# A change to a kernel

A Trainium2 kernel in Tile. Each change is traced through the code before it is run; then its result is given, and at the end why.

## The inputs

From the reference program:

~~~python
D_MODEL = 1024
BATCH = 1
SEQ = 512
DEPTH = 1
CHUNK = 64
EPS = 1e-6
ATT_HEADS = 16
ATT_KV_HEADS = 2
HEAD_DIM = 64
ATT_GROUP = ATT_HEADS // ATT_KV_HEADS
ATT_WIDTH = ATT_HEADS * HEAD_DIM
KV_WIDTH = ATT_KV_HEADS * HEAD_DIM
WINDOW = 128
WINDOW_CHUNKS = WINDOW // CHUNK
KEY_BLOCK = (WINDOW_CHUNKS + 1) * CHUNK
ROPE_DIM = HEAD_DIM // 4
ROPE_THETA = 500000.0
SG_BLOCK = 128
SG_GROUPS = 8
SG_WIDTH = 1024
SG_GROUP_WIDTH = SG_WIDTH // SG_GROUPS
N_BRANCHES = 2
IN_SIZES = [ATT_WIDTH, KV_WIDTH, KV_WIDTH, ATT_WIDTH,
            SG_WIDTH, SG_WIDTH, SG_WIDTH,
            N_BRANCHES * D_MODEL]
IN_WIDTH = int(sum(IN_SIZES))
IN_SPLITS = [int(s) for s in np.cumsum(IN_SIZES)[:-1]]
N_META = 16
D_MIX = D_MODEL
D_POOL = D_MIX // 4
POOL_WINDOWS = (2, 4, 8, 16)
POOL_GROUPS = len(POOL_WINDOWS)
POOL_GW = D_POOL // POOL_GROUPS
D_CONV = D_MIX // 4
CONV_K = 31
D_RNN = D_MIX - D_POOL - D_CONV
RG_HEADS = 8
RG_HD = D_RNN // RG_HEADS
RG_CONV_K = 4
RG_C = 8.0
def setup_inputs(seed=0):
    out = dict(first_inputs(seed))
    for name, value in second_inputs(seed + 1).items():
        if name != "x":
            out[name + "_2"] = value
    return out
def setup_inputs(seed=0):
    import zlib
    import numpy as np
    out = dict(_drawn_inputs(seed))
    spreads = {}
    factors = {'b_merge': 23.925,
     'att_sinks': 48.332,
     'sg_ln_g': 8.0,
     'sg_ln_b': 40.453,
     'convb_dw_b_2': 5.869,
     'convb_ln_g_2': 3.67,
     'convb_ln_b_2': 8.0,
     'rg_b_a_2': 62.499,
     'rg_b_x_2': 42.084,
     'sg_b': 3.02}
    for name, (base, spread) in spreads.items():
        noise = np.random.default_rng([zlib.crc32(name.encode()), seed]).standard_normal(out[name].shape)
        drawn = base * np.exp(spread * noise) if base else spread * noise
        out[name] = __import__('jax').numpy.asarray(drawn.astype(out[name].dtype))
    for name, factor in factors.items():
        out[name] = (out[name] * factor).astype(out[name].dtype)
    return out
~~~

## The kernel

This version passes the check below. Parts that the changes do not touch are left out, as marked.

~~~python
from collections import deque
from contextlib import ExitStack
import numpy as np
import concourse.bass as bass
import concourse.tile as tile
from concourse import mybir
from concourse.masks import make_identity
from concourse._compat import with_exitstack
F32 = mybir.dt.float32
F32R = mybir.dt.float32r
AF = mybir.ActivationFunctionType
ALU = mybir.AluOpType
# ... lines 13 to 15 left out
S = 512
D = 1024
NM = 16
T2 = S + NM
NEG = -1e30
C_BM, C_PS, C_DW, C_DB, C_LG, C_LB, C_RW, C_RB, C_BA, C_BX, C_LAM, C_N = (
    0, 16, 18, 80, 82, 84, 86, 102, 106, 110, 114, 118)
class Weights:
    def __init__(self, nc, pool, chunks):
        self.nc, self.pool, self.chunks = nc, pool, chunks
        self.raw_free = deque(["r0", "r1"])
        self.sets = deque([(pool, "w0"), (pool, "w1")])
        self.raw = {}
        self.ready = {}
        self.retired = set()
        self.lows = deque()
        self.n_dma = self.n_split = self.n_get = 0
    def load(self, most=9):
        while self.n_dma < len(self.chunks) and self.raw_free and self.n_dma < most + self.n_get:
            ap, a, b = self.chunks[self.n_dma]
            tag = self.raw_free.popleft()
# ... lines 37 to 40 left out
    def split(self):
        nc = self.nc
        _, a, b = self.chunks[self.n_split]
        raw, rtag = self.raw.pop(self.n_split)
        pool, tag = self.sets.popleft()
        t = pool.tile([128, 2, a, b], F32R, tag=tag, name="wsp")
        h = a // 2
        parts = (slice(0, h), slice(h, a))
        for s in parts:
            nc.scalar.activation(out=t[:, 0, s, :], in_=raw[:, s, :], func=AF.Copy)
        def low():
            for s in parts:
                nc.vector.tensor_tensor(out=t[:, 1, s, :], in0=raw[:, s, :],
                                        in1=t[:, 0, s, :].bitcast(F32), op=ALU.subtract)
            self.raw_free.append(rtag)
        self.lows.append(low)
        self.ready[self.n_split] = (t, (pool, tag))
        self.n_split += 1
    def flush(self):
        while self.lows:
            self.lows.popleft()()
# ... lines 62 to 66 left out
    def get(self):
        while self.n_split <= self.n_get:
            self.flush()
            self.load()
            self.split()
        self.flush()
        i = self.n_get
        self.n_get += 1
        t, key = self.ready.pop(i)
        return t, key
    def release(self, key):
        if key[1] not in self.retired:
            self.sets.append(key)
    def lend(self, tag):
        self.retired.discard(tag)
        self.sets.append((self.pool, tag))
    def retire(self, tag):
        self.retired.add(tag)
        self.sets = deque(k for k in self.sets if k[1] != tag)
@with_exitstack
def two_blocks_kernel(ctx: ExitStack, tc: tile.TileContext, d, out):
    nc = tc.nc
    ctx.enter_context(tc.manual_schedule())
    cp = ctx.enter_context(tc.tile_pool(name="cp", bufs=1))
    sp = ctx.enter_context(tc.tile_pool(name="sp", bufs=1))
    gbp = ctx.enter_context(tc.tile_pool(name="gbp", bufs=2))
    pp = ctx.enter_context(tc.tile_pool(name="pp", bufs=2))
    tfp = ctx.enter_context(tc.tile_pool(name="tfp", bufs=2))
    trp = ctx.enter_context(tc.tile_pool(name="trp", bufs=1))
    sm = ctx.enter_context(tc.tile_pool(name="sm", bufs=4))
    pm = ctx.enter_context(tc.tile_pool(name="pm", bufs=4, space=PSUM))
    pt = ctx.enter_context(tc.tile_pool(name="pt", bufs=2, space=PSUM))
    def slot(i, shape, dt, name):
        return sp.tile(shape, dt, tag=f"S{i}", name=name)
    def bank(shape=(128, 512)):
        return pm.tile(list(shape), F32, tag="mm", name="mm")
# ... lines 103 to 112 stand in the diff
    def ca(w, c, r=0):
        return (w[r:r + 1024, c:c + 256].rearrange("(k p) n -> p k n", p=128), 8, 256)
    def cb(w, c, r=0):
        return [(w[r + 512 * h:r + 512 * h + 512, c:c + 512].rearrange("(k p) n -> p k n", p=128), 4, 512)
                for h in range(2)]
    chunks = [ca(w_in, 1024), ca(w_in, 0), ca(w_in, 2304)]
    chunks += [ca(w_in, 256), ca(w_in, 2560), ca(w_in, 512), ca(w_in, 2816), ca(w_in, 768), ca(w_in, 3072)]
    chunks += cb(w_in, 3328) + cb(w_in, 3840)
    chunks += [ca(w_in, 4352 + 256 * i) for i in range(4)]
    chunks += [ca(w_in, 1280 + 256 * i) for i in range(4)]
    chunks += [ca(w_in, 5376 + 256 * i) for i in range(8)]
# ... lines 124 to 132 stand in the diff
        return cb(d["w_down_2"], 0, 1024 * q) + cb(d["w_down_2"], 512, 1024 * q)
    chunks += c_up(0) + c_up(1) + c_dn(0) + c_up(2) + c_dn(1) + c_up(3) + c_dn(2) + c_dn(3)
    W = Weights(nc, sp, chunks)
    pending = []
    now = [0]
    auto = [True]
    def later(fn, n=1, prio=1):
        pending.append((now[0] + n, prio, len(pending), fn))
    def tick():
        now[0] += 1
        due = sorted((e for e in pending if e[0] <= now[0]), key=lambda e: (e[0], e[1], e[2]))
        for e in due:
# ... lines 145 to 158 stand in the diff
        load(out=xt[:, t, :], in_=d["x"][t * 128:(t + 1) * 128, :])
    ident = cp.tile([128, 128], F32, name="ident")
    make_identity(nc, ident)
    cols = cp.tile([128, C_N], F32, name="cols")
    cs = gbp.tile([128, 2, 512], F32, tag="gb", name="cs")
    permf = tfp.tile([128, 512], F32, tag="tf", name="permf")
    maskf = pp.tile([128, 1024], F32, tag="p", name="maskf")
    ind = cp.tile([128, 128], F32, name="ind")
    sink = cp.tile([128, 16], F32, name="sink")
    load(out=permf[:, 0:128], in_=d["perm"])
    load(out=cs, in_=d["rope"].rearrange("a p n -> p a n"))
    load(out=maskf[64:66, :], in_=d["maskk"])
    load(out=ind[64:66, :], in_=d["ind"])
    load(out=sink, in_=d["att_sinks"].partition_broadcast(128))
    W.load()
    load(out=cols, in_=d["cols"])
    nsink = cp.tile([128, 16], F32, name="nsink")
    nh = cp.tile([128, 1], F32, name="nh")
    nc.gpsimd.memset(nh, -0.5)
    perm = cp.tile([128, 128], F32R, name="perm")
    def rstd_of(ss, n, scale=1.0 / D):
        ms = sm.tile([128, 1], F32, tag="ms", name="ms")
        nc.gpsimd.tensor_scalar(out=ms[:n], in0=ss, scalar1=scale, scalar2=EPS, op0=ALU.mult, op1=ALU.add)
        rs = sm.tile([128, 1], F32, tag="rs", name="rs")
        nc.gpsimd.tensor_tensor(out=rs[:n], in0=ms[:n], in1=nh[:n], op=ALU.pow)
        return rs
    def rms(x, n, g, dst, junk):
        ss = sm.tile([128, 1], F32, tag="ss", name="ss")
        act(out=junk, in_=x, func=AF.Square, accum_out=ss[:n])
        rs = rstd_of(ss[:n], n)
        stt(out=dst, in0=x, scalar=rs[:n], in1=g[:n], op0=ALU.mult, op1=ALU.mult)
    def tr8(nat, n, hi, lo, c0):
        t2 = bank2([128, 8, 128])
        for k in range(8):
            nc.tensor.transpose(t2[:, k, 0:n], nat[0:n, k * 128:(k + 1) * 128], ident[0:n, 0:n])
        act(out=hi[:, :, c0:c0 + n], in_=t2[:, :, 0:n], func=AF.Copy)
        tt(out=lo[:, :, c0:c0 + n], in0=t2[:, :, 0:n], in1=f32(hi[:, :, c0:c0 + n]), op=ALU.subtract)
    def split2(hi, lo, src, scale=None):
        if scale is None:
            act(out=hi, in_=src, func=AF.Copy)
            tt(out=lo, in0=src, in1=f32(hi), op=ALU.subtract)
        else:
            act(out=hi, in_=src, func=AF.Copy, scale=scale)
            stt(out=lo, in0=src, scalar=scale, in1=f32(hi), op0=ALU.mult, op1=ALU.subtract)
    def mmT(parts, w, m, xh, xl, nk=8, mid=True):
        c = slice(m * 128, m * 128 + 128)
        for k in range(nk):
            for ps, s in parts:
                mm(ps, w[:, 0, k, c], xh[:, k, s], start=(k == 0), stop=False)
                mm(ps, w[:, 0, k, c], xl[:, k, s], start=False, stop=False)
            if mid and k == nk * 3 // 4 - 1:
                tick()
        for k in range(nk):
            for ps, s in parts:
                mm(ps, w[:, 1, k, c], xh[:, k, s], start=False, stop=(k == nk - 1))
    def mmN(ps, w, k0, xh, xl, t, start, stop, nk=4, kk=None):
        c = slice(t * 128, t * 128 + 128)
        ks = list(range(nk)) if kk is None else kk
        for i, k in enumerate(ks):
            mm(ps, xh[:, k0 + k, c], w[:, 0, k, :], start=start and i == 0, stop=False)
            mm(ps, xl[:, k0 + k, c], w[:, 0, k, :], start=False, stop=False)
            mm(ps, xh[:, k0 + k, c], w[:, 1, k, :], start=False, stop=stop and i == len(ks) - 1)
    full = slice(0, 512)
    hT = slot(0, [128, 8, 512], F32R, "hTh"), slot(1, [128, 8, 512], F32R, "hTl")
    def h_norm(t):
        rms(xt[:, t, :], 128, g1, xt[:, t, :], slot(3, [128, 1024], F32, "junk"))
    def h_tr(t):
        tr8(xt[:, t, :], 128, hT[0], hT[1], t * 128)
# ... lines 227 to 235 left out
    ts(out=nsink, in0=sink, scalar1=-1.0, scalar2=None, op0=ALU.mult)
    kt = slot(4, [128, 4096], F32R, "kt")
# ... lines 238 to 240 left out
    vt = slot(7, [128, 4096], F32R, "vt")
# ... lines 242 to 250 left out
    aT = slot(2, [128, 8, 512], F32, "aT")
    uT = slot(3, [128, 8, 512], F32, "uT")
    hs = {}
    hst = [slot(5 + i, [128, 4, 2, 512], F32R, "hs") for i in range(2)]
# ... lines 255 to 257 left out
    def rope(ps, done):
        qh = trp.tile([128, T2], F32R, tag="qh", name="qh")
        ql = trp.tile([128, T2], F32R, tag="ql", name="ql")
        t1 = tfp.tile([128, 512], F32, tag="tf", name="t1")
        act(out=qh[:, full], in_=ps, func=AF.Copy)
        tt(out=t1, in0=ps, in1=cs[:, 0, :], op=ALU.mult)
        tt(out=ql[:, full], in0=ps, in1=f32(qh[:, full]), op=ALU.subtract)
        def rot():
            p2 = bank()
            mm(p2, perm, qh[:, full], start=True, stop=False)
            mm(p2, perm, ql[:, full], start=False, stop=True)
            tt(out=p2, in0=p2, in1=cs[:, 1, :], op=ALU.mult)
            tt(out=t1, in0=t1, in1=p2, op=ALU.add)
            later(lambda: done(t1), 1, 2)
        later(rot, 2, 2)
    def k_done(t1):
        for g in range(2):
            src = t1[g * 64:g * 64 + 64, :]
            act(out=KS[g * 64:g * 64 + 64, g, :], in_=src, func=AF.Copy)
            if g == 0:
                act(out=KS[64:128, 0, :], in_=src, func=AF.Copy)
            act(out=KH[0:64, g, 1:4, 0:128], in_=src[:, 0:384].rearrange("p (m k) -> p m k", m=3), func=AF.Copy)
            act(out=KH[0:64, g, 1:4, 128:256], in_=src[:, 128:512].rearrange("p (m k) -> p m k", m=3), func=AF.Copy)
# ... lines 281 to 286 left out
    def q_done(j):
        Q, jj = divmod(j, 2)
        def f(t1):
            h = hs[Q] = hst[Q % 2]
            for par in range(2):
                s = 2 * jj + par
                src = t1[par * 64:par * 64 + 64, :]
                act(out=h[0:64, s, :, :], in_=src.unsqueeze(1).to_broadcast([64, 2, 512]), func=AF.Copy)
                if par:
                    act(out=h[64:128, s, 1, :], in_=src, func=AF.Copy)
            def low():
                for par in range(2):
                    s = 2 * jj + par
                    r = slice(par * 64, par * 64 + 64)
                    tt(out=h[64:128, s, 1, :], in0=t1[r, :], in1=f32(h[r, s, 1, :]), op=ALU.subtract)
            later(low, 1, 2)
        return f
    def v_tile(ps):
        t1 = tfp.tile([128, 512], F32, tag="tf", name="vT")
        act(out=t1, in_=ps, func=AF.Copy)
        def f():
            p2 = bank([128, 4, 2, 64])
            for m in range(4):
                nc.tensor.transpose(p2[:, m, :, :].rearrange("p g c -> p (g c)"),
                                    t1[:, m * 128:m * 128 + 128], ident)
            split2(VP[:, 0, :, :, 64:128], VP[:, 1, :, :, 64:128], p2)
        later(f, 2)
    def score(Q, m):
        g, h = Q // 2, hs[Q]
        q = slice(m * 128, m * 128 + 128)
        k0 = max(m - 1, 0)
# ... lines 318 to 324 left out
        stt(out=neg, in0=mx, scalar=-0.125, in1=nsink[:, 4 * Q:4 * Q + 4], op0=ALU.mult, op1=ALU.min)
        dsk = sm.tile([128, 4], F32, tag="dsk", name="dsk")
        tt(out=dsk, in0=sink[:, 4 * Q:4 * Q + 4], in1=neg, op=ALU.add)
# ... lines 328 to 338 left out
        tt(out=den, in0=den, in1=es, op=ALU.add)
# ... lines 340 to 344 left out
    def probT(Q, m, p):
        nb = 2 if m else 1
        t2 = bank2([128, 2, 512])
# ... lines 348 to 358 left out
    def pv(Q, m):
        g = Q // 2
        k0 = max(m - 1, 0)
        nb = 2 if m else 1
        ps = bank()[:, 0:256]
# ... lines 364 to 374 left out
    halves = (slice(0, 256), slice(256, 512))
    def projT(w, m, hv=False):
        ps = bank()
# ... lines 378 to 393 left out
        ps = projT(cur["w"][0], j % 2)
# ... lines 395 to 397 left out
    w, key = W.get()
# ... lines 399 to 419 left out
    ts(out=nl, in0=lam, scalar1=-1.0, scalar2=None, op0=ALU.mult)
    tt(out=e_, in0=lam, in1=nl, op=ALU.max)
    ts(out=spl, in0=nl, scalar1=0.0, scalar2=None, op0=ALU.max)
# ... lines 423 to 447 left out
        (w0, k0), (w1, k1) = vp["w"]
        ps = bank()
# ... lines 450 to 459 left out
    fill = Uq[2:4] + Uu[2:4] + Uq[4:6] + Uu[4:6] + Uq[6:8] + Uu[6:8] + Uv
# ... lines 461 to 470 left out
    gA = gbp.tile([128, 1024], F32, tag="gb", name="gA")
    nc.sync.dma_start(out=gA, in_=d["sg_ln_g"].partition_broadcast(128))
    gB = gbp.tile([128, 1024], F32, tag="gb", name="gB")
# ... lines 474 to 477 left out
    def ln(t):
        st = sm.tile([128, 2, 6], F32, tag="st", name="st")
        for h in range(2):
            nc.vector.bn_stats(out=st[:, h, :], in_=vg[:, t, h * 512:h * 512 + 512])
        mv = sm.tile([128, 2], F32, tag="mv", name="mv")
        nc.vector.bn_aggr(out=mv, in_=st)
        rs = rstd_of(mv[:, 1:2], 128, 1.0)
        stt(out=vg[:, t, :], in0=vg[:, t, :], scalar=mv[:, 0:1], in1=gA, op0=ALU.subtract, op1=ALU.mult)
        stt(out=vg[:, t, :], in0=vg[:, t, :], scalar=rs, in1=gB, op0=ALU.mult, op1=ALU.add)
    w0, k0 = W.get()
# ... lines 488 to 498 left out
        later(lambda t=t: ln(t))
# ... lines 500 to 506 left out
    def sg_wT():
        t2 = bank2([128, 8, 128])
        for g in range(8):
            nc.tensor.transpose(t2[:, g, :], swn[:, g, :], ident)
        act(out=swT[0:64, :, :], in_=t2[0:64, :, :], func=AF.Copy)
        act(out=swT[64:128, :, 64:128], in_=t2[64:128, :, 64:128], func=AF.Copy)
        nc.gpsimd.memset(swT[64:128, :, 0:64], 0.0)
    later(sg_wT, 2)
    for m in range(8):
        act(out=uT[:, m, :], in_=uT[:, m, :], func=AF.Gelu)
    for m in range(8):
        if m % 2 == 0:
            w, key = W.get()
        ps = projT(w, m % 2)
        z = tfp.tile([128, 512], F32, tag="tf", name="zs")
        act(out=z, in_=ps, func=AF.Silu)
        tt(out=uT[:, m, :], in0=uT[:, m, :], in1=z, op=ALU.mult)
        if m % 2:
            W.release(key)
        tick()
    def mix(g):
        ps = bank()
        for n in range(4):
            mm(ps[:, n * 128:n * 128 + 128], vg[:, n, g * 128:g * 128 + 128], swT[:, g, :],
               start=True, stop=True)
        t1 = tfp.tile([128, 512], F32, tag="tf", name="mx")
        tt(out=t1.rearrange("p (n i) -> p n i", n=4), in0=ps.rearrange("p (n i) -> p n i", n=4),
           in1=sgb[:, g, :].unsqueeze(1).to_broadcast([128, 4, 128]), op=ALU.add)
        tt(out=uT[:, g, :], in0=uT[:, g, :], in1=t1, op=ALU.mult)
    ah = slot(4, [128, 8, 512], F32R, "ah")
    al = slot(6, [128, 8, 512], F32R, "al")
    for m in range(8):
        if m % 2 == 0:
            w, key = W.get()
        ps = projT(w, m % 2)
        z = tfp.tile([128, 512], F32, tag="tf", name="za")
        act(out=z, in_=ps, func=AF.Silu)
        tt(out=aT[:, m, :], in0=aT[:, m, :], in1=z, op=ALU.mult)
        split2(ah[:, m, :], al[:, m, :], aT[:, m, :])
        if m % 2:
            W.release(key)
        mix(m)
        tick()
    gT = slot(7, [128, 8, 512], F32, "ga"), slot(5, [128, 8, 512], F32, "gs")
    for m in range(16):
        if m % 2 == 0:
            w, key = W.get()
        ps = projT(w, m % 2)
        act(out=gT[m // 8][:, m % 8, :], in_=ps, func=AF.Sigmoid, bias=cols[:, C_BM + m:C_BM + m + 1])
        if m % 2:
            W.release(key)
        tick()
    sh = slot(0, [128, 8, 512], F32R, "sh")
    sl = slot(1, [128, 8, 512], F32R, "sl")
    h = slot(2, [128, 4, 1024], F32, "h")
    nc.sync.dma_start(out=h, in_=d["x"].rearrange("(t p) n -> p t n", p=128))
    for m in range(8):
        if m % 2 == 0:
            w, key = W.get()
        ps = bank()
        mmT([(ps, full)], w, m % 2, ah, al)
        tt(out=gT[0][:, m, :], in0=gT[0][:, m, :], in1=ps, op=ALU.mult)
        split2(sh[:, m, :], sl[:, m, :], uT[:, m, :])
        if m % 2:
            W.release(key)
        tick()
    gA = gbp.tile([128, 1024], F32, tag="gb", name="gF")
    nc.sync.dma_start(out=gA, in_=d["final_g"].partition_broadcast(128))
    gB = gbp.tile([128, 1024], F32, tag="gb", name="gM")
    nc.sync.dma_start(out=gB, in_=d["mix_norm_g_2"].partition_broadcast(128))
    W.lend("S3")
    yh = slot(4, [128, 8, 512], F32R, "yh")
    yl = slot(6, [128, 8, 512], F32R, "yl")
    for m in range(8):
        if m % 2 == 0:
            w, key = W.get()
        ps = bank()
        mmT([(ps, full)], w, m % 2, sh, sl)
        y = tfp.tile([128, 512], F32, tag="tf", name="y")
        tt(out=y, in0=gT[1][:, m, :], in1=ps, op=ALU.mult)
        tt(out=y, in0=gT[0][:, m, :], in1=y, op=ALU.add)
        split2(yh[:, m, :], yl[:, m, :], y)
        if m % 2:
            W.release(key)
        tick()
    rt = slot(5, [128, 4096], F32, "rawsm")
    sw = slot(7, [128, 2, 1792], F32R, "sw")
# ... lines 594 to 596 left out
    for nm, c0, nt in (("rg_w_a_2", 512, 4), ("rg_w_x_2", 1024, 4), ("pool_w_2", 1536, 2)):
        wv = d[nm].rearrange("(t e) c d -> e c t d", e=2)
        dst = rt[:, c0:c0 + nt * 128].rearrange("p (t n) -> p t n", t=nt)
        for e in range(2):
            nc.sync.dma_start(out=dst[e * 64:e * 64 + 64, :, e * 64:e * 64 + 64], in_=wv[e])
    mt = rt[:, 2048:3072]
    nc.sync.dma_start(out=mt[0:NM, :], in_=d["meta_tokens_2"])
    rt2 = rt[:, 3072:4096]
    def two_phase(xh, xl, evict):
        pss = []
        w0, k0 = W.get()
        for t in range(4):
            pss.append(bank())
            mmN(pss[t], w0, 0, xh, xl, t, True, False)
            tick()
        W.release(k0)
        w1, k1 = W.get()
        for t in range(4):
            mmN(pss[t], w1, 4, xh, xl, t, False, True)
            evict(t, 0, pss[t])
            tick()
        W.release(k1)
        w0, k0 = W.get()
        w1, k1 = W.get()
        for t in range(4):
            ps = bank()
            mmN(ps, w0, 0, xh, xl, t, True, False)
            tick()
            mmN(ps, w1, 4, xh, xl, t, False, True)
            evict(t, 1, ps)
            if t == 3:
                W.release(k0)
                W.release(k1)
# ... lines 630 to 637 stand in the diff
    later(meta, 4)
    def ev_o(t, half, ps):
        c = slice(half * 512, half * 512 + 512)
        tt(out=h[:, t, c], in0=h[:, t, c], in1=ps, op=ALU.add)
        if half:
            ht = h[:, t, :]
            s1 = sm.tile([128, 1], F32, tag="ss", name="s1")
            s2 = sm.tile([128, 1], F32, tag="s2", name="s2")
            act(out=rt2, in_=ht, func=AF.Square, accum_out=s1)
            tt(out=ht, in0=ht, in1=gA, op=ALU.mult)
            act(out=rt2, in_=ht, func=AF.Square, accum_out=s2)
            r1_ = rstd_of(s1, 128)
            nc.gpsimd.tensor_scalar(out=s2, in0=s2, scalar1=r1_, scalar2=r1_, op0=ALU.mult, op1=ALU.mult)
            r2_ = rstd_of(s2, 128)
            rr = sm.tile([128, 1], F32, tag="rr", name="rr")
            nc.gpsimd.tensor_tensor(out=rr, in0=r1_, in1=r2_, op=ALU.mult)
            def fin():
                nat = pp.tile([128, 1024], F32, tag="p", name="nat")
# ... lines 656 to 662 stand in the diff
    A = slice(0, NM + 256)
    B = slice(NM + 256, T2)
    R = slice(NM, T2)
    cv = slot(5, [128, 3392], F32, "cv")
    glu = cv[:, 0:1088].rearrange("p (j n) -> p j n", j=2)
# ... lines 668 to 675 stand in the diff
        if k == 0:
# ... lines 677 to 689 stand in the diff
        return t2
    wg = W.get(), W.get()
    for s in (A, B):
        n = s.stop - s.start
        for i in range(4):
            ps = bank()[:, 0:n]
            m = i % 2
            mmT([(ps, s)], wg[i // 2][0], m, u2[0], u2[1], mid=False)
            if i < 2:
# ... lines 699 to 706 stand in the diff
    cxt = slot(4, [128, 3200], F32, "cxt")
    cx = cxt[:, 0:2128].rearrange("p (j n) -> p j n", j=4)
    ppl = cxt[:, 2128:3184].rearrange("p (j n) -> p j n", j=2)
# ... lines 710 to 715 stand in the diff
        t2 = proj2(w, j % 2)
        for i, s in ((0, A), (1, B)):
            n = s.stop - s.start
# ... lines 719 to 773 stand in the diff
        cg.append(c)
        for m in range(2):
# ... lines 776 to 834 stand in the diff
            o = t2[:, hf, :]
            n = slice(hf * 512, hf * 512 + 512)
            for k in range(2):
# ... lines 838 to 931 stand in the diff
        fT[q] = tuple(slot(i, [128, 8, 512], F32R, "f") for i in fslots[q])
        fh, fl = fT[q]
        def fin(m, ps):
            r = tfp.tile([128, 512], F32, tag="tf", name="r")
            act(out=r, in_=ps, func=AF.Relu)
            act(out=fh[:, m, :], in_=r, func=AF.Square)
            tt(out=r, in0=r, in1=r, op=ALU.mult)
            tt(out=fl[:, m, :], in0=r, in1=f32(fh[:, m, :]), op=ALU.subtract)
        m = 0
        if q == 0:
            ws = [W.get(), W.get()]
            pss = [bank() for _ in range(4)]
            for s in halves:
                for i in range(4):
                    mmT([(pss[i][:, s], s)], ws[i // 2][0], i % 2, u3[0], u3[1], mid=False)
                    if s is halves[1]:
                        fin(i, pss[i])
                    tick()
            for _, key in ws:
                W.release(key)
            m = 4
        while m < 8:
            if m % 2 == 0:
                w, key = W.get()
            ps = bank()
            mmT([(ps, full)], w, m % 2, u3[0], u3[1])
            fin(m, ps)
            if m % 2:
                W.release(key)
            tick()
            m += 1
    def down(q):
        fh, fl = fT.pop(q)
        def ev(t, half, ps):
            c = slice(half * 512, half * 512 + 512)
            tt(out=h[:, t, c], in0=h[:, t, c], in1=ps, op=ALU.add)
            if q == 3 and half:
                nat = pp.tile([128, 1024], F32, tag="p", name="nat")
                rms(h[:, t, :], 128, gB, h[:, t, :], nat)
# ... lines 971 to 1017 left out
_WHOLE = ["x", "norm_g", "w_in", "att_sinks", "sg_w", "sg_b", "sg_ln_g", "sg_ln_b", "w_att_out", "w_sg_out",
          "w_o", "w_in_2", "pool_w_2", "convb_pw_w_2", "rg_w_a_2", "rg_w_x_2", "w_out_2", "mix_norm_g_2",
          "mlp_norm_g_2", "w_up_2", "w_down_2"]
_PLAIN = ["final_g", "meta_tokens_2", "final_norm_g_2"]
def kernel(**inputs):
# ... lines 1023 to 1028 left out
    arrays["cols"] = _cols(a)
# ... lines 1030 to 1032 left out
    for n, v in arrays.items():
        v = np.ascontiguousarray(v)
        feed[f"in_{n}_dram"] = v
        d[n] = nc.dram_tensor(f"in_{n}_dram", v.shape, mybir.dt.from_np(v.dtype), kind="ExternalInput").ap()
# ... lines 1037 to 1041 left out
~~~

## The check

Each version is built for the chip and then run in the instruction-level simulator with its race detector on. The run must end, and the outputs must be finite and agree with the reference within bounds. A version can fail by a data race, a semaphore race, a deadlock, NaN or inf, wrong values, a read of memory that it has not written, or a refusal by the build. The simulator fills memory that was never written with NaN and refuses most reads of bytes that still belong to an earlier tile. Tile gives a tile its slot at its first write; tiles of one tag take their slots in the order in which the code first writes them, while other ready work may be reordered; a deadlock over slots is found when the kernel is built.

## Change 1, to the kernel above

~~~diff
--- before.py
+++ after.py
@@ -103,10 +103,25 @@
     def bank2(shape):
         return pt.tile(list(shape), F32, tag="t2", name="t2")
     act = nc.scalar.activation
-    tt = nc.vector.tensor_tensor
-    ts = nc.vector.tensor_scalar
-    stt = nc.vector.scalar_tensor_tensor
-    mm = nc.tensor.matmul
+    est = {"pe": 0.0, "dve": 0.0}
+    fillers = []
+    def vec(f):
+        def g(**k):
+            n = 1
+            for x in k["out"].shape[1:]:
+                n *= x
+            est["dve"] = max(est["dve"], est["pe"]) + 60 + 1.04 * n
+            return f(**k)
+        return g
+    tt = vec(nc.vector.tensor_tensor)
+    ts = vec(nc.vector.tensor_scalar)
+    stt = vec(nc.vector.scalar_tensor_tensor)
+    def mm(out, lhsT, rhs, start, stop):
+        n = 1
+        for x in rhs.shape[1:]:
+            n *= x
+        est["pe"] += n * 0.42 + 1
+        nc.tensor.matmul(out, lhsT, rhs, start=start, stop=stop)
     def f32(ap):
         return ap.bitcast(F32)
     w_in, w_in2 = d["w_in"], d["w_in_2"]
@@ -124,9 +139,9 @@
     chunks += [ca(d["w_att_out"], 256 * i) for i in range(4)]
     chunks += [ca(d["w_sg_out"], 256 * i) for i in range(4)]
     chunks += cb(d["w_o"], 0) + cb(d["w_o"], 512)
-    chunks += [ca(w_in2, c) for c in (512, 256, 1280, 1536, 768, 1024, 0)]
+    chunks += [ca(w_in2, c) for c in (512, 256, 1280, 1536, 0, 768, 1024)]
     chunks += [(d["w_out_2"][r:r + 256, :].rearrange("(k p) n -> p k n", p=128), 2, 1024)
-               for r in (512, 768, 0, 256)]
+               for r in (0, 512, 768, 256)]
     def c_up(q):
         return [ca(d["w_up_2"], 1024 * q + 256 * i) for i in range(4)]
     def c_dn(q):
@@ -145,14 +160,17 @@
             pending.remove(e)
         for e in due:
             e[3]()
+        est["dve"] += 2300 * len(W.lows)
         W.flush()
+        for f in fillers:
+            f()
         if auto[0]:
             W.pump()
     load = nc.sync.dma_start
     xt = slot(2, [128, 4, 1024], F32, "xt")
     for t in range(2):
         load(out=xt[:, t, :], in_=d["x"][t * 128:(t + 1) * 128, :])
-    g1 = gbp.tile([128, 1024], F32, tag="gb", name="g1")
+    g1 = gbp.tile([128, 1056], F32, tag="gb", name="g1")[:, 0:1024]
     load(out=g1, in_=d["norm_g"].partition_broadcast(128))
     W.load(1)
     for t in range(2, 4):
@@ -630,8 +648,8 @@
             tick()
     u2 = slot(0, [128, 8, T2], F32R, "u2h"), slot(1, [128, 8, T2], F32R, "u2l")
     natm = pp.tile([128, 1024], F32, tag="p", name="natm")
+    rms(mt[0:NM, :], NM, gB, natm[0:NM, :], rt2[0:NM, :])
     def meta():
-        rms(mt[0:NM, :], NM, gB, natm[0:NM, :], rt2[0:NM, :])
         tr8(natm, NM, u2[0], u2[1], 0)
         act(out=sw[:, 0, :], in_=rt[:, 0:1792], func=AF.Copy)
         tt(out=sw[:, 1, :], in0=rt[:, 0:1792], in1=f32(sw[:, 0, :]), op=ALU.subtract)
@@ -656,7 +674,7 @@
                 stt(out=nat, in0=ht, scalar=rr, in1=gB, op0=ALU.mult, op1=ALU.mult)
                 ts(out=ht, in0=ht, scalar1=r1_, scalar2=None, op0=ALU.mult)
                 later(lambda: tr8(nat, 128, u2[0], u2[1], NM + t * 128), 2)
-            later(fin)
+            later(fin, 2)
     two_phase(yh, yl, ev_o)
     W.retire("S3")
     W.retire("S3")
@@ -668,8 +686,10 @@
     acc = cv[:, 1088:2112].rearrange("p (j n) -> p j n", j=2)
     sg = cv[:, 2112:3168].rearrange("p (j n) -> p j n", j=2)
     nc.gpsimd.memset(glu[:, :, 0:16], 0.0)
-    taps = deque()
-    def tap(j, hf, k):
+    taps = deque((j, hf, k) for hf in range(2) for j in range(2) for k in range(31))
+    ready = [0]
+    def tap():
+        j, hf, k = taps.popleft()
         src = glu[:, j, 2 + k + hf * 256:2 + k + hf * 256 + 256]
         dst = acc[:, j, halves[hf]]
         wk = cols[:, C_DW + 31 * j + k:C_DW + 31 * j + k + 1]
@@ -677,13 +697,11 @@
             ts(out=dst, in0=src, scalar1=wk, scalar2=cols[:, C_DB + j:C_DB + j + 1], op0=ALU.mult, op1=ALU.add)
         else:
             stt(out=dst, in0=src, scalar=wk, in1=dst, op0=ALU.mult, op1=ALU.add)
-    for hf in range(2):
-        for j in range(2):
-            for k in range(31):
-                taps.append((j, hf, k))
-    def conv(n):
-        for _ in range(min(n, len(taps))):
-            tap(*taps.popleft())
+    def fill():
+        while taps and len(taps) > 124 - ready[0] and est["dve"] < est["pe"] + 2600:
+            tap()
+    fillers.append(fill)
+    est["dve"] = est["pe"]
     def proj2(w, m):
         t2 = bank2([128, 2, 512])
         mmT([(t2[:, 0, 0:272], A), (t2[:, 1, 0:256], B)], w, m, u2[0], u2[1])
@@ -699,8 +717,7 @@
                 act(out=sg[:, m, s], in_=ps, func=AF.Sigmoid)
             else:
                 tt(out=glu[:, m, 16 + s.start:16 + s.stop], in0=ps, in1=sg[:, m, s], op=ALU.mult)
-            if s is B:
-                conv(6)
+                ready[0] += 31
             tick()
     for _, key in wg:
         W.release(key)
@@ -710,6 +727,33 @@
     nc.gpsimd.memset(cx[:, :, 0:4], 0.0)
     r0 = slot(6, [128, 2, 4, T2], F32, "r0")
     xc, ra = r0[:, 0], r0[:, 1]
+    xs = {}
+    r1 = {}
+    def conv4(j):
+        for k in range(3):
+            stt(out=xc[:, j, :], in0=cx[:, j, 1 + k:1 + k + T2],
+                scalar=cols[:, C_RW + 4 * j + k:C_RW + 4 * j + k + 1], in1=xc[:, j, :],
+                op0=ALU.mult, op1=ALU.add)
+    def g_hi(j):
+        if j in (1, 2):
+            t = gbp.tile([128, 2, T2], F32R, tag="gb", name="xs")
+            xs[j] = t[:, 0, :], t[:, 1, :]
+        else:
+            xs[j] = (trp.tile([128, T2], F32R, tag="qh", name="xh"), trp.tile([128, T2], F32R, tag="ql", name="xl"))
+        act(out=xs[j][0], in_=xc[:, j, :], func=AF.Copy)
+    def g_lo(j):
+        tt(out=xs[j][1], in0=xc[:, j, :], in1=f32(xs[j][0]), op=ALU.subtract)
+    def g_mm(j):
+        xh, xl = xs.pop(j)
+        for c0, cb_, dst in ((512, C_BA, ra), (1024, C_BX, r1["ri"])):
+            c = slice(c0 + j * 128, c0 + j * 128 + 128)
+            t2 = bank2([128, 2, 512])
+            for i, s in ((0, A), (1, B)):
+                ps = t2[:, i, 0:s.stop - s.start]
+                mm(ps, sw[:, 0, c], xh[:, s], start=True, stop=False)
+                mm(ps, sw[:, 0, c], xl[:, s], start=False, stop=False)
+                mm(ps, sw[:, 1, c], xh[:, s], start=False, stop=True)
+                act(out=dst[:, j, s], in_=ps, func=AF.Sigmoid, bias=cols[:, cb_ + j:cb_ + j + 1])
     for j in range(4):
         if j % 2 == 0:
             w, key = W.get()
@@ -719,55 +763,100 @@
             act(out=cx[:, j, 4 + s.start:4 + s.stop], in_=t2[:, i, 0:n], func=AF.Copy)
             act(out=xc[:, j, s], in_=t2[:, i, 0:n], func=AF.Identity,
                 scale=cols[:, C_RW + 4 * j + 3:C_RW + 4 * j + 4], bias=cols[:, C_RB + j:C_RB + j + 1])
-        conv(7)
-        for k in range(3):
-            stt(out=xc[:, j, :], in0=cx[:, j, 1 + k:1 + k + T2],
-                scalar=cols[:, C_RW + 4 * j + k:C_RW + 4 * j + k + 1], in1=xc[:, j, :],
-                op0=ALU.mult, op1=ALU.add)
+        later(lambda j=j: conv4(j), 2)
+        later(lambda j=j: g_hi(j), 3 if j < 3 else 4)
+        later(lambda j=j: g_lo(j), 4 if j < 3 else 5)
+        later(lambda j=j: g_mm(j), (8, 7, 6, 6)[j])
         if j % 2:
             W.release(key)
         tick()
-    r1 = slot(3, [128, 2, 4, T2], F32, "r1")
-    ri, rm = r1[:, 0], r1[:, 1]
-    def g_split(j):
-        xh = trp.tile([128, T2], F32R, tag="qh", name="xh")
-        xl = trp.tile([128, T2], F32R, tag="ql", name="xl")
-        split2(xh, xl, xc[:, j, :])
-        later(lambda: g_mm(j, xh, xl))
-    def g_mm(j, xh, xl):
-        for c0, cb_, dst in ((512, C_BA, ra), (1024, C_BX, ri)):
-            c = slice(c0 + j * 128, c0 + j * 128 + 128)
-            t2 = bank2([128, 2, 512])
-            for i, s in ((0, A), (1, B)):
-                ps = t2[:, i, 0:s.stop - s.start]
-                mm(ps, sw[:, 0, c], xh[:, s], start=True, stop=False)
-                mm(ps, sw[:, 0, c], xl[:, s], start=False, stop=False)
-                mm(ps, sw[:, 1, c], xh[:, s], start=False, stop=True)
-                act(out=dst[:, j, s], in_=ps, func=AF.Sigmoid, bias=cols[:, cb_ + j:cb_ + j + 1])
-        if j < 3:
-            g_split(j + 1)
-        else:
-            later(rg1)
+    t_ = slot(3, [128, 2, 4, T2], F32, "r1")
+    r1["ri"], r1["rm"] = t_[:, 0], t_[:, 1]
+    ri, rm = t_[:, 0], t_[:, 1]
+    two = (slice(0, 2), slice(2, 4))
     def rg1():
         for j in range(4):
             act(out=rm[:, j, :], in_=ra[:, j, :], func=AF.Tanh, scale=ncl[:, j:j + 1])
             act(out=ra[:, j, :], in_=ra[:, j, :], func=AF.Exp, scale=cl[:, j:j + 1])
-        for j in (0, 2):
-            c = slice(j, j + 2)
+        for c in two:
             tt(out=ri[:, c, :], in0=ri[:, c, :], in1=xc[:, c, :], op=ALU.mult)
             act(out=xc[:, c, :], in_=ra[:, c, :], func=AF.Square)
+    def rg2():
+        for c in two:
             stt(out=rm[:, c, :], in0=xc[:, c, :], scalar=1.0, in1=rm[:, c, :], op0=ALU.add, op1=ALU.mult)
-        later(rg2, 2)
-    def rg2():
-        for j in (0, 2):
-            c = slice(j, j + 2)
             act(out=rm[:, c, :], in_=rm[:, c, :], func=AF.Sqrt)
+    def rg3():
+        for c in two:
             tt(out=ri[:, c, :], in0=ri[:, c, :], in1=rm[:, c, :], op=ALU.mult)
-            for i in (j, j + 1):
+            for i in range(c.start, c.stop):
                 nc.vector.tensor_tensor_scan(out=xc[:, i, :], data0=ra[:, i, :], data1=ri[:, i, :], initial=0.0,
                                              op0=ALU.mult, op1=ALU.add)
-    g_split(0)
+                est["dve"] += 1150
+    def gate(j):
+        return cg[j // 2][:, j % 2, :]
+    def rg4():
+        for j in range(4):
+            act(out=gate(j), in_=gate(j), func=AF.Gelu_apprx_tanh)
+    def rg5():
+        for j in range(4):
+            tt(out=gate(j), in0=gate(j), in1=xc[:, j, R], op=ALU.mult)
+            act(out=y2[0][:, 4 + j, :], in_=gate(j), func=AF.Copy)
+    def rg6():
+        for j in range(4):
+            tt(out=y2[1][:, 4 + j, :], in0=gate(j), in1=f32(y2[0][:, 4 + j, :]), op=ALU.subtract)
+        W.lend("S6")
+        W.lend("S3")
+    def win(dst, src, n, lo_):
+        tt(out=dst[:, lo_:T2], in0=src[:, lo_:T2], in1=src[:, lo_ - n:T2 - n], op=ALU.add)
+    wa, wb = sg[:, 0, :], sg[:, 1, :]
+    pooled = {}
+    def pool_sum(m):
+        u = ppl[:, m, :]
+        win(wa, u, 1, 1)
+        win(wb, wa, 2, 3)
+        both = (wa, 2), (wb, 4)
+        if m:
+            win(wa, wb, 4, 7)
+            win(wb, wa, 8, 15)
+            both = (wa, 8), (wb, 16)
+        o = tfp.tile([128, 512], F32, tag="tf", name="pooled")
+        for e, (s, n) in enumerate(both):
+            p0 = slice(64 * e, 64 * e + 64)
+            stt(out=o[p0, :], in0=s[p0, R], scalar=1.0 / n, in1=u[p0, R], op0=ALU.mult, op1=ALU.subtract)
+        xh = trp.tile([128, T2], F32R, tag="qh", name="ph")
+        act(out=xh[:, full], in_=o, func=AF.Copy)
+        pooled[m] = o, xh
+    def pool_lo(m):
+        o, xh = pooled[m]
+        xl = trp.tile([128, T2], F32R, tag="ql", name="pl")
+        tt(out=xl[:, full], in0=o, in1=f32(xh[:, full]), op=ALU.subtract)
+        pooled[m] = xh, xl
+    def pool_mm(m):
+        xh, xl = pooled[m]
+        ps = bank()
+        c = slice(1536 + m * 128, 1536 + m * 128 + 128)
+        mm(ps, sw[:, 0, c], xh[:, full], start=True, stop=False)
+        mm(ps, sw[:, 0, c], xl[:, full], start=False, stop=False)
+        mm(ps, sw[:, 1, c], xh[:, full], start=False, stop=True)
+        act(out=ppl[:, m, 0:512], in_=ps, func=AF.Copy, scale=cols[:, C_PS + m:C_PS + m + 1])
+    def pool_out(m):
+        split2(y2[0][:, m, :], y2[1][:, m, :], ppl[:, m, 0:512])
+    w, key = W.get()
+    for m in range(2):
+        t2 = proj2(w, m)
+        for i, s in ((0, A), (1, B)):
+            act(out=ppl[:, m, s], in_=t2[:, i, 0:s.stop - s.start], func=AF.Copy)
+        if m == 0:
+            later(rg1, 5)
+            later(rg2, 7)
+            later(rg3, 8)
+        later(lambda m=m: pool_sum(m), (4, 5)[m])
+        later(lambda m=m: pool_lo(m), (5, 6)[m])
+        later(lambda m=m: pool_mm(m), (6, 7)[m], 0)
+        tick()
+    W.release(key)
     cg = []
+    y2 = []
     for jj in range(2):
         w, key = W.get()
         c = pp.tile([128, 2, 512], F32, tag="p", name="cg")
@@ -776,59 +865,15 @@
             ps = bank()
             mmT([(ps, R)], w, m, u2[0], u2[1])
             act(out=c[:, m, :], in_=ps, func=AF.Copy)
-            conv(8)
+            if jj == 1 and m == 1:
+                y2 += [slot(0, [128, 8, 512], F32R, "y2h"), slot(1, [128, 8, 512], F32R, "y2l")]
+                rg4()
+                rg5()
+                pool_out(0)
+                pool_out(1)
+                later(rg6)
             tick()
         W.release(key)
-    w, key = W.get()
-    y2 = []
-    for m in range(2):
-        t2 = proj2(w, m)
-        for i, s in ((0, A), (1, B)):
-            act(out=ppl[:, m, s], in_=t2[:, i, 0:s.stop - s.start], func=AF.Copy)
-        if m == 0:
-            for j in range(4):
-                g = cg[j // 2][:, j % 2, :]
-                act(out=g, in_=g, func=AF.Gelu_apprx_tanh)
-        else:
-            y2 += [slot(0, [128, 8, 512], F32R, "y2h"), slot(1, [128, 8, 512], F32R, "y2l")]
-            for j in range(4):
-                g = cg[j // 2][:, j % 2, :]
-                tt(out=g, in0=g, in1=xc[:, j, R], op=ALU.mult)
-                split2(y2[0][:, 4 + j, :], y2[1][:, 4 + j, :], g)
-        tick()
-    W.release(key)
-    def win(dst, src, n, lo_):
-        tt(out=dst[:, lo_:T2], in0=src[:, lo_:T2], in1=src[:, lo_ - n:T2 - n], op=ALU.add)
-    wa, wb = sg[:, 0, :], sg[:, 1, :]
-    def pool_sum(m):
-        u = ppl[:, m, :]
-        win(wa, u, 1, 1)
-        win(wb, wa, 2, 3)
-        two = (wa, 2), (wb, 4)
-        if m:
-            win(wa, wb, 4, 7)
-            win(wb, wa, 8, 15)
-            two = (wa, 8), (wb, 16)
-        xh = trp.tile([128, T2], F32R, tag="qh", name="ph")
-        xl = trp.tile([128, T2], F32R, tag="ql", name="pl")
-        o = tfp.tile([128, 512], F32, tag="tf", name="pooled")
-        for e, (s, n) in enumerate(two):
-            p0 = slice(64 * e, 64 * e + 64)
-            stt(out=o[p0, :], in0=s[p0, R], scalar=1.0 / n, in1=u[p0, R], op0=ALU.mult, op1=ALU.subtract)
-        split2(xh[:, full], xl[:, full], o)
-        later(lambda: pool_mm(m, xh, xl))
-    def pool_mm(m, xh, xl):
-        ps = bank()
-        c = slice(1536 + m * 128, 1536 + m * 128 + 128)
-        mm(ps, sw[:, 0, c], xh[:, full], start=True, stop=False)
-        mm(ps, sw[:, 0, c], xl[:, full], start=False, stop=False)
-        mm(ps, sw[:, 1, c], xh[:, full], start=False, stop=True)
-        split2(y2[0][:, m, :], y2[1][:, m, :], ps, cols[:, C_PS + m:C_PS + m + 1])
-    W.lend("S6")
-    gA = gbp.tile([128, 1024], F32, tag="gb", name="gL")
-    nc.sync.dma_start(out=gA, in_=d["mlp_norm_g_2"].partition_broadcast(128))
-    gB = gbp.tile([128, 1024], F32, tag="gb", name="gE")
-    nc.sync.dma_start(out=gB, in_=d["final_norm_g_2"].partition_broadcast(128))
     def mm_out(t2, w, k0, t, start, stop):
         c = slice(t * 128, t * 128 + 128)
         for hf in range(2):
@@ -838,94 +883,121 @@
                 mm(o, y2[0][:, k0 + k, c], w[:, 0, k, n], start=start and k == 0, stop=False)
                 mm(o, y2[1][:, k0 + k, c], w[:, 0, k, n], start=False, stop=False)
                 mm(o, y2[0][:, k0 + k, c], w[:, 1, k, n], start=False, stop=stop and k == 1)
-    def ln_back(hf, t, xn):
-        t2 = cvp[hf]
+    cb = {}
+    def cv_in(hf):
+        pn = bank([128, 2, 2, 128])
+        for t in range(2):
+            o = hf * 256 + t * 128
+            for j in range(2):
+                nc.tensor.transpose(pn[:, t, j, :], acc[:, j, o:o + 128], ident)
+        pn = pn.rearrange("p t j c -> p t (j c)")
+        mvs = []
+        for t in range(2):
+            st = sm.tile([128, 6], F32, tag="st1", name="st1")
+            nc.vector.bn_stats(out=st, in_=pn[:, t, :])
+            mv = sm.tile([128, 2], F32, tag="mv", name="mv")
+            nc.vector.bn_aggr(out=mv, in_=st)
+            mvs.append((mv, rstd_of(mv[:, 1:2], 128, 1.0)))
+            est["dve"] += 500
+        cb[hf] = pn, mvs
+    def cv_norm(hf):
+        pn, mvs = cb[hf]
+        xn = tfp.tile([128, 2, 256], F32, tag="tf", name="xn")
+        for t in range(2):
+            ts(out=xn[:, t, :], in0=pn[:, t, :], scalar1=mvs[t][0][:, 0:1], scalar2=mvs[t][1],
+               op0=ALU.subtract, op1=ALU.mult)
+        cb[hf] = xn
+    def cv_back(hf):
+        xn = cb[hf]
+        t2 = bank([128, 2, 256])
         for j in range(2):
-            nc.tensor.transpose(t2[:, j, t * 128:t * 128 + 128], xn[:, j * 128:j * 128 + 128], ident)
-        if t == 1:
-            xh = trp.tile([128, 2, 256], F32R, tag="qh", name="sh")
-            xl = trp.tile([128, 2, 256], F32R, tag="ql", name="sl")
-            for j in range(2):
-                a = acc[:, j, halves[hf]]
-                act(out=a, in_=t2[:, j, :], func=AF.Silu, scale=cols[:, C_LG + j:C_LG + j + 1],
-                    bias=cols[:, C_LB + j:C_LB + j + 1])
-                split2(xh[:, j, :], xl[:, j, :], a)
-            later(lambda: pw(hf, xh, xl))
-    cvp = {}
-    def ln_t(hf, t):
-        if t == 0:
-            cvp[hf] = bank([128, 2, 256])
-        pn = bank()[:, 0:256]
-        o = hf * 256 + t * 128
+            for t in range(2):
+                nc.tensor.transpose(t2[:, j, t * 128:t * 128 + 128], xn[:, t, j * 128:j * 128 + 128], ident)
+        xh = trp.tile([128, 2, 256], F32R, tag="qh", name="sh")
         for j in range(2):
-            nc.tensor.transpose(pn[:, j * 128:j * 128 + 128], acc[:, j, o:o + 128], ident)
-        st = sm.tile([128, 6], F32, tag="st1", name="st1")
-        nc.vector.bn_stats(out=st, in_=pn)
-        mv = sm.tile([128, 2], F32, tag="mv", name="mv")
-        nc.vector.bn_aggr(out=mv, in_=st)
-        rs = rstd_of(mv[:, 1:2], 128, 1.0)
-        xn = tfp.tile([128, 512], F32, tag="tf", name="xn")[:, 0:256]
-        ts(out=xn, in0=pn, scalar1=mv[:, 0:1], scalar2=rs, op0=ALU.subtract, op1=ALU.mult)
-        later(lambda: ln_back(hf, t, xn))
-    def pw(hf, xh, xl):
+            a = acc[:, j, halves[hf]]
+            act(out=a, in_=t2[:, j, :], func=AF.Silu, scale=cols[:, C_LG + j:C_LG + j + 1],
+                bias=cols[:, C_LB + j:C_LB + j + 1])
+        act(out=xh, in_=acc[:, :, halves[hf]], func=AF.Copy)
+        cb[hf] = xh
+    def cv_lo(hf):
+        xl = trp.tile([128, 2, 256], F32R, tag="ql", name="sl")
+        tt(out=xl, in0=acc[:, :, halves[hf]], in1=f32(cb[hf]), op=ALU.subtract)
+        cb[hf] = cb[hf], xl
+    def cv_pw(hf):
+        xh, xl = cb[hf]
+        ps = bank([128, 2, 256])
         for m in range(2):
-            ps = bank()[:, 0:256]
             i = 0
             for j in range(2):
                 c = slice(j * 256 + m * 128, j * 256 + m * 128 + 128)
                 for wl, x_ in ((0, xh), (0, xl), (1, xh)):
-                    mm(ps, sw[:, wl, c], x_[:, j, :], start=(i == 0), stop=(i == 5))
+                    mm(ps[:, m, :], sw[:, wl, c], x_[:, j, :], start=(i == 0), stop=(i == 5))
                     i += 1
-            split2(y2[0][:, 2 + m, halves[hf]], y2[1][:, 2 + m, halves[hf]], ps)
-    wo = [W.get() for _ in range(3)]
-    W.lend("S3")
-    pool_sum(0)
+        act(out=y2[0][:, 2:4, halves[hf]], in_=ps, func=AF.Copy)
+        cb[hf] = ps
+    def cv_out(hf):
+        tt(out=y2[1][:, 2:4, halves[hf]], in0=cb[hf], in1=f32(y2[0][:, 2:4, halves[hf]]), op=ALU.subtract)
+    cv_steps = (cv_in, cv_norm, cv_back, cv_lo, cv_pw, cv_out)
+    def first_half():
+        for i, f in enumerate(cv_steps):
+            later(lambda f=f: f(0), 2 + i, 0)
+    wo = []
     for t in range(4):
+        if t == 1:
+            while len(taps) > 62:
+                tap()
+            first_half()
         t2 = bank2([128, 2, 512])
-        for i, k0 in enumerate((4, 6, 0)):
+        for i, k0 in enumerate((0, 4, 6)):
+            if t == 0:
+                wo.append(W.get())
             mm_out(t2, wo[i][0], k0, t, i == 0, i == 2)
-            if t == 0 and i == 0:
-                tick()
-                pool_sum(1)
-                tick()
-                tick()
-            if t == 0 and i == 1:
-                tick()
-            conv(6)
             tick()
         tt(out=h[:, t, :], in0=h[:, t, :], in1=t2.rearrange("p a n -> p (a n)"), op=ALU.add)
-        if t == 1:
-            for i in range(2):
-                ln_t(0, i)
     for _, key in wo:
         W.release(key)
-    conv(len(taps))
-    for t in range(2):
-        ln_t(1, t)
-    u3 = slot(4, [128, 8, 512], F32R, "u3h"), None
+    while taps:
+        tap()
+    fillers.clear()
+    gA = gbp.tile([128, 1024], F32, tag="gb", name="gL")
+    nc.sync.dma_start(out=gA, in_=d["mlp_norm_g_2"].partition_broadcast(128))
+    gB = gbp.tile([128, 1024], F32, tag="gb", name="gE")
+    nc.sync.dma_start(out=gB, in_=d["final_norm_g_2"].partition_broadcast(128))
+    while pending:
+        tick()
     wd, kd = W.get()
     def last(t):
         t2 = bank2([128, 2, 512])
         mm_out(t2, wd, 2, t, True, True)
         tt(out=h[:, t, :], in0=h[:, t, :], in1=t2.rearrange("p a n -> p (a n)"), op=ALU.add)
-        nat = pp.tile([128, 1024], F32, tag="p", name="nat")
-        rms(h[:, t, :], 128, gA, nat, nat)
-        return nat
-    nats = [last(0)]
-    tick()
-    nats.append(last(1))
-    tick()
-    tick()
-    tick()
-    u3 = u3[0], slot(5, [128, 8, 512], F32R, "u3l")
-    tr8(nats[0], 128, u3[0], u3[1], 0)
-    nats.append(last(2))
-    tr8(nats[1], 128, u3[0], u3[1], 128)
-    nats.append(last(3))
+    nats = {}
+    def u_norm(t):
+        nats[t] = pp.tile([128, 1024], F32, tag="p", name="nat")
+        rms(h[:, t, :], 128, gA, nats[t], nats[t])
+    def u_tr(t):
+        tr8(nats.pop(t), 128, u3[0], u3[1], t * 128)
+    cv_in(1)
+    last(0)
+    cv_norm(1)
+    u_norm(0)
+    last(1)
+    cv_back(1)
+    cv_lo(1)
+    cv_pw(1)
+    cv_out(1)
+    u_norm(1)
+    u3 = slot(4, [128, 8, 512], F32R, "u3h"), slot(5, [128, 8, 512], F32R, "u3l")
+    u_tr(0)
+    last(2)
+    u_tr(1)
+    u_norm(2)
+    last(3)
+    u_norm(3)
     W.release(kd)
     W.retire("S3")
-    later(lambda: tr8(nats[2], 128, u3[0], u3[1], 256), 3)
-    later(lambda: tr8(nats[3], 128, u3[0], u3[1], 384), 4)
+    later(lambda: u_tr(2), 3)
+    later(lambda: u_tr(3), 4)
     fT = {}
     fslots = {0: (3, 7), 1: (0, 1), 2: (3, 7), 3: (0, 1)}
     def up(q):
~~~

### Trace

1. Hunks in order.
- Wrappers `vec` and `mm` add host-side counters.
- The `w_in2` and `w_out_2` chunk orders change.
- `tick` gains `fillers`.
- `g1` widens tag `gb` (2 slots) to 1056 floats.
- `rms` for `natm` (tag `p`) moves ahead of `meta`, and `later(fin, 2)` comes one tick later.
- `tap`/`fill`/`ready` work on `glu` and `acc` in S5.
- `conv4`, `g_hi`, `g_lo`, `g_mm` use `gb`, `qh`/`ql` (1 slot each) and `t2` (2 slots).
- `rg1` to `rg6` use S6, S3, `cg` and `y2`. The pool steps move earlier.
- `cv_*` use `mm`, `tf`, `qh`/`ql`. `last`/`u_norm`/`u_tr` use `p`, S4, S5.

2. Wrappers. `k["out"]` needs a keyword, and every printed `tt`, `ts`, `stt` call has `out=`. Printed `mm` calls give three positional operands plus `start`, `stop`. Calls in left-out lines cannot be read.

3. Chunk order. `w_in2` is now 512, 256 (`wg`), 1280, 1536 (j loop), 0 (pool), 768, 1024 (`cg`), and the code gets them in that order. `w_out_2` rows 0, 512, 768, 256 meet `enumerate((0, 4, 6))` and `wd` with k0=2. 128·k0 equals the row each time.

4. `gb`: `[128, 2, T2]` is 4224 bytes, and 1056·4 = 4224, so the tag grows 256 bytes in all. The total cannot be formed, because the `cp` and `sm` tiles are partly left out.

5. `natm`/`fin`. `gB` is `gM`, and its DMA precedes the `rms`. With `ev_o(t)` at now=n: `fin(t)` runs at n+2, before `ev_o(t+1)`, and `tr8(t)` at n+4. At n+4, `tr8(t)` and `fin(t+1)` tie on time and priority, and `tr8(t)` has the smaller index. After `two_phase`, now=n+1. `tr8(2)` comes at n+2 and `tr8(3)` at n+4, while pass A gives four ticks (to n+5), so both precede pass B. The `cv` memset takes S5 from `rt`, whose last users were `meta` and `ev_o(3)`; `fin` does not touch `rt2`.

6. Taps. `ready[0] += 31` sits in the `else`: A m=0, A m=1, B m=0, B m=1. The deque order is hf0 j0, hf0 j1, hf1 j0, hf1 j1. The last read of hf0 ends at 2+30+256 = 288 = 16+272, the end of A. hf1 ends at 544 = 16+528. Nothing is read early.

7. Ticks of the j loop, `proj2` giving a mid tick. From T=0: j=0 queues at 1, so conv4(0) 3, g_hi 4, g_lo 5, g_mm 9. j=1 queues at 3: 5, 6, 7, 10. j=2 at 5: 7, 8, 9, 11. j=3 at 7: 9, 11, 12, 13. `t_` is made after tick 8, before g_mm(0) uses `r1["ri"]`. xs[1] and xs[2] use `gb` after `fin(3)`, the last reader of `gM`.

8. Does `qh` with one slot deadlock? xs[0] is read at 9 and xs[3] first written at 11. g_mm(3) and pool_sum(0) are both due at 13, and pool_sum first-writes a new `qh`. The index is `len(pending)`. At 7, after removals, 5 entries remain, so conv4, g_hi, g_lo, g_mm of j=3 get 5, 6, 7, 8. At 9, five remain (m1, m2, h3, l3, m3), so rg1, rg2, rg3 get 5, 6, 7 and pool_sum(0) gets 8. It is an exact tie at (13, 1, 8). The sort is stable over `pending`, where g_mm(3) stands first. The read comes first, so no cycle.

9. Pool and gates. pool_sum(0) 13, rg1 and pool_lo(0) 14, pool_mm(0) 15 frees `qh`, rg2 and pool_sum(1) 16, rg3 and pool_lo(1) 17, pool_mm(1) 18. The last `cg` iteration has its mid tick at 19, then rg4, rg5 and pool_out follow, and rg6 runs at 20. rg1 follows g_mm(3), and rg5 follows the scans. `y2` takes S0/S1 after the last `mmT` reading u2.

10. `t2` slots. At mid ticks 9 and 11 `proj2` holds one `t2` open while `g_mm` makes two more. The second needs the first's slot, and the first's two Sigmoid reads are already issued. With slots taken from a free pool this is satisfied; only strict rotation would bind it to the open tile, and the code shows no such rule.

11. Is S3 still a weight tile when `f` takes it? rg6 lends S6 and S3 at 20. Two original sets plus these make four, filled at most by rows 0, 512, 768 and 256. The three `wo` releases come after tick 32. `while pending` runs no tick, since cv_out(0) ran at 30. So no `up` chunk is split before `W.retire("S3")`, and `kd` is released first. That closes it.

12. Convolution tail. The forced loop at t=1 leaves at most 62 taps, so hf0 is complete. Steps run at 25 to 30, within ticks 24 to 32. `pn` fills exactly one bank (512 floats). In `cv_pw` group m=1 starts only after m=0 has stopped; the Trainium skill's PSUM page says `first_mm` clears bits over the bank but not data, so m=0 keeps its sums. `cv_out` reads one PSUM input and one SBUF input. `cb = {}` hides the helper `cb`, whose calls all came earlier.

13. Final part. `last(0)` and `last(1)` read y2 columns 0:256, written by tick 30. `cv_out(1)` precedes `last(2)`. The `p` tiles live are 0 and 1, then both are transposed, then 2 and 3. u3l takes S5 after `cv_lo(1)`, the last `acc` reader. `u_tr(2)` and `u_tr(3)` land on ticks 3 and 4, before the second half of `up(0)`.

14. Weighing. No printed line shows a fault. The riskiest new access is pool_sum(0)'s write of `qh` against g_mm(3)'s read, closed by the stable sort in `tick`. The nested `t2` tiles and the unseen space total remain as residual risk. The forecast is a pass.

Verdict before the run: it passes the check (chance of passing: 84 in 100).

### Result

The version passed the check.

## Why change 1 passed

A near version read memory that it had not written, or went out of bounds:

~~~text
RuntimeError: Attempt to read data for sbuf tensor r1_4688 (id: 391) accessed memory that's potentially conflicting with
  - wsp_3917 (line 46, id: 341)
~~~

From that version to this one:

~~~diff
--- before.py
+++ after.py
@@ -848,7 +848,7 @@
             act(out=ppl[:, m, s], in_=t2[:, i, 0:s.stop - s.start], func=AF.Copy)
         if m == 0:
-            later(rg1, 3)
-            later(rg2, 5)
-            later(rg3, 6)
+            later(rg1, 5)
+            later(rg2, 7)
+            later(rg3, 8)
         later(lambda m=m: pool_sum(m), (4, 5)[m])
         later(lambda m=m: pool_lo(m), (5, 6)[m])
~~~

The weakest place is the hand-set order of `rg1` after `g_mm(3)`. `rg1` reads `ra[:, j, :]` and `ri[:, c, :]` for all four j, and before `rg1` only `g_mm(j)` writes them.

Counting ticks from the start of the j loop, j=3 queues its steps at 7, so `g_mm(3)` runs at 7+6 = 13. The first pool `proj2` returns after tick 9. Here `later(rg1, 5)` gives 14, after the write; `rg2` follows at 16, `rg3` at 17, and `rg5` at 19 reads the scans' results.

With `later(rg1, 3)` the near version runs `rg1` at 12. `g_mm(0)`, `g_mm(1)` and `g_mm(2)` have run at 9, 10 and 11, but `g_mm(3)` has not. Column 3 of `ri` lies in the tile named "r1" in S3, whose bytes were last a split weight tile, since S3 had been lent to `W`. The message names `r1_4688` against `wsp_3917`. The read is likely the `ri[:, c, :]` multiply for `slice(2, 4)`; the message does not name the instruction.

The rule is from the code and the message: `later` fixes program order, a dependency can only reach a write already issued, and a read before its write finds the earlier tile's bytes.

On a chip. No chip run of this version is shown, and a pass in the simulator leaves that open.

The trace in hindsight. The forecast was right. Step 9 decided it, with "rg1 follows g_mm(3)", built on step 7's counts: 13 for `g_mm(3)` against 14 for `rg1`. That is exactly the margin whose loss the near version shows, though step 14 names another access, the `qh` tie, as riskiest. The recount of that tie holds: both entries are (13, 1, 8), and `g_mm(3)` stands first in `pending`. The pass settles the doubts left in steps 4 and 10: the space fits, and the nested `t2` tiles build without a deadlock. Steps 2 and 4 rested partly on left-out lines, and step 10 on an assumption about slots taken from a free pool.

To carry over. Where steps are issued through hand-counted delays, count the absolute tick of the last writer of each column and of the first step that reads all columns, whenever either queueing point or delay moves.
